# A change to a kernel

A Trainium2 kernel in raw Bass. Each change is traced through the code before it is run; then its result is given, and at the end why.

## The inputs

From the reference program:

~~~python
D_MODEL = 2048
BATCH = 1
SEQ = 512
DEPTH = 1
DEC_BATCH = 8
DEC_SEQ = 8
PAST_LEN = 2048
PAGE_SIZE = 128
ATT_WIDTH = D_MODEL // 2
SSM_WIDTH = D_MODEL - ATT_WIDTH
HEAD_DIM = 128
N_ATT_HEADS = ATT_WIDTH // HEAD_DIM
SSM_GROUP = 16
N_SSM_GROUPS = SSM_WIDTH // SSM_GROUP
SSM_STATE = 64
D_FF = 4 * D_MODEL
Q_BLOCK = 128
ALPHA = (2 * DEPTH) ** 0.25
BETA = (8 * DEPTH) ** -0.25
LN_EPS = 1e-5
N_MOD = 6
IN_COLS = 3 * ATT_WIDTH + N_ATT_HEADS + SSM_WIDTH
SCALE = HEAD_DIM ** -0.5
FORGET_BIAS_LO = 2.0
FORGET_BIAS_HI = 10.0
kernel_name = "fox_s5_parallel_heads_deepnorm_adaln_step"
~~~

The reference program's inputs, by name, type and shape:

~~~text
x_prompt: float32 [1, 512, 2048]
x_sample: float32 [8, 8, 2048]
c_prompt: float32 [1, 2048]
c_sample: float32 [8, 2048]
cache_k: float32 [1, 160, 128, 8, 128]
cache_v: float32 [1, 160, 128, 8, 128]
cache_logf: float32 [1, 160, 128, 8]
state_ssm_re: float32 [1, 8, 64, 64]
state_ssm_im: float32 [1, 8, 64, 64]
page_table: int32 [8, 16]
w_ada: float32 [1, 2048, 12288]
b_ada: float32 [1, 12288]
w_in: float32 [1, 2048, 4104]
b_f: float32 [1, 8]
w_o: float32 [1, 2048, 2048]
a_re: float32 [1, 64, 64]
a_im: float32 [1, 64, 64]
log_dt: float32 [1, 64]
b_re: float32 [1, 64, 64, 16]
b_im: float32 [1, 64, 64, 16]
c_re: float32 [1, 64, 16, 64]
c_im: float32 [1, 64, 16, 64]
d_skip: float32 [1, 64, 16]
w_glu: float32 [1, 64, 16, 32]
b_glu: float32 [1, 64, 32]
ln1_g: float32 [1, 2048]
ln1_b: float32 [1, 2048]
w_up: float32 [1, 2048, 8192]
w_down: float32 [1, 8192, 2048]
ln2_g: float32 [1, 2048]
ln2_b: float32 [1, 2048]
~~~

## The kernel

This version passes the check below. Parts that the changes do not touch are left out, as marked.

~~~python
import math
from contextlib import ExitStack
import concourse.bass as bass
from concourse import mybir
ALU = mybir.AluOpType
ACT = mybir.ActivationFunctionType
AX = mybir.AxisListType
F32 = mybir.dt.float32
F32R = mybir.dt.float32r
I32 = mybir.dt.int32
P = 128
D = 2048
KC = D // P
SEQ = 512
NB = 8
NQ = 8
NS = NB * NQ
# ... lines 18 to 24 left out
PAGES = PAST // PAGE
# ... lines 26 to 31 left out
GP = G // 2
# ... lines 33 to 47 left out
GK = 2
CW = 512
# ... lines 50 to 61 left out
def program(nc, a, o):
    with ExitStack() as ctx:
        base = 16512
        end = 229368
        def at(name, shape, off, dt=F32):
            n = 4
            for s in shape[1:]:
                n *= s
            assert base + off + n <= end, (name, base + off + n, end)
            return nc.alloc_sbuf_tensor_at(name, shape, dt, offset=base + off)
        REUSED = {"page0": ("ada_full0", 176), "page1": ("ada_full1", 176), "page2": ("ada_full2", 176),
# ... lines 73 to 79 left out
                  "D_out": ("v_out", 64), "exp": ("p_T", 32), "pt_t": ("p_t", 32), "pt_ev": ("kout", 8),
                  "o_n": ("kturn", 8), "o_T": ("tokT", 3), "o_ev": ("lfT", 1), "z2": ("lfo", 1),
                  "mix_hi": ("X_re", 16), "mix_lo": ("X_im", 16), "mix_lo_v": ("silu", 1), "x1": ("X_t", 16), "r_hi": ("X_T", 16),
                  "r_lo": ("s_acc", 16), "r_sq": ("S_ev", 16), "y_row": ("y_acc", 16), "y_out": ("gelu", 16),
                  "y_acc2": ("glu", 16), "qz0": ("gain", 1), "qz": ("powers", 1), "draw0": ("bb", 1),
                  "raw_full3": ("k_out", 32), "raw_full4": ("zg_in", 64), "raw_full5": ("adb_full2", 816),
                  "p_sum": ("scT", 1), "selj": ("lf_l", 1), "x1_in": ("wf_in", 16), "g2_in": ("gb_in", 48), "fin_q": ("sig", 16),
# ... lines 87 to 92 left out
        def S(name):
            if name in REUSED:
                name = REUSED[name][0]
            if name not in sems:
                sems[name] = ctx.enter_context(nc.semaphore(name))
            return sems[name]
        pos = [0]
        def const(name, shape, dt=F32):
# ... lines 101 to 103 left out
            t = at(name, shape, pos[0], dt)
            pos[0] += -(-n // 32) * 32
            return t
        W0 = 20224
        ident = const("ident", [P, P])
        diag = const("diag", [P, P])
        scT = const("scT", [P, KC, 32])
# ... lines 111 to 115 left out
        FIN0 = pos[0]
# ... lines 117 to 119 left out
        LOGF0 = pos[0]
# ... lines 121 to 128 left out
        assert pos[0] <= W0, pos[0]
# ... lines 130 to 137 left out
        xsm = at("xsm", [P, KC, 2 * NS], X0 + 65536, F32R)
        R0 = X0 + 73728
        ps = [ctx.enter_context(nc.psum_tensor(f"ps{i}", [P, 512], F32)) for i in range(8)]
# ... lines 141 to 172 left out
        PJ = [("k", AW, 0), ("k", AW + CW, 1), ("q", 0, 0), ("q", CW, 1),
# ... lines 174 to 191 left out
        def split_act(e, g, gl, first, hid):
# ... lines 193 to 195 left out
            nc.scalar.activation(whi[gl % NW][:, :, :], rawt(g)[:, :, :], ACT.Copy).then_inc(S("w_hi"), 1)
# ... lines 197 to 204 left out
        def pe_chunk(e, c, g0, gl0, kinds, nk, hi, lo, sm, free, after=None, need=None, close=True, end=None,
                     tiles=range(TILES), where=bank):
            for gi in range(nk // GK if end is None else end):
                e.wait_ge(S("w_lo"), g0 + gi + 1)
                hw, lw = whi[(gl0 + gi) % NW], wlo[(gl0 + gi) % NW]
                for k2 in range(GK):
                    k = gi * GK + k2
                    for t in tiles:
# ... lines 213 to 216 left out
                        acc = ps[where(t, c)]
# ... lines 218 to 266 left out
        GROUPS = [(t, q) for t in range(NT) for q in range(4)] + [(NT, 0), (NT, 1)]
# ... lines 268 to 286 left out
        def turn_keep(e, t):
            for i, (tt, q) in enumerate(GROUPS):
# ... lines 289 to 296 left out
                nc.scalar.activation(dst, src, ACT.Copy).then_inc(S("a_val"), 1)
        def modulate(e, own, j):
# ... lines 299 to 317 left out
            nc.vector.tensor_tensor(xsm[:, ks, NS:2 * NS], xsv[:, ks, :], xsm[:, ks, 0:NS].bitcast(F32),
                                    ALU.subtract).then_inc(S("m_low"), 1)
        def modulate_high(e, j):
            for k in range(4 * j, 4 * j + 4):
                e.wait_ge(S("m_val"), k + j + 1)
                nc.scalar.activation(xhi[:, k, :], xv[:, k, :], ACT.Copy).then_inc(S("m_hi"), 1)
            e.wait_ge(S("m_val"), 5 * j + 5)
            ks = slice(4 * j, 4 * j + 4)
            nc.scalar.activation(xsm[:, ks, 0:NS], xsv[:, ks, :], ACT.Copy).then_inc(S("m_hi"), 1)
# ... lines 327 to 345 left out
        def turn_cols(e, name, i, shift):
            _, q = GROUPS[i]
# ... lines 348 to 356 left out
        def turn_dst(i, half):
# ... lines 358 to 360 left out
            return xsm[:, 8 * q:8 * q + 8, half * NS:half * NS + NS]
        def turn_src(i):
            t, _ = GROUPS[i]
            return val2[i % 2][:, :].rearrange("p (k n) -> p k n", k=4 if t < NT else 8)
        def turn_act(e, name, i):
            e.wait_ge(S(name + "_val"), NGR + i + 1)
            nc.scalar.activation(turn_dst(i, 0), turn_src(i), ACT.Copy).then_inc(S(name + "_hi"), 1)
# ... lines 368 to 444 left out
        def ada_slot(e, x):
# ... lines 446 to 450 left out
            for q in (2 * ph, 2 * ph + 1) if x < NGP else ():
                g = (n - ADA1) * NGC + q
                e.wait_ge(S(f"adb_full{g % 3}"), ADB0[g % 3] + 16 * (g // 3) + 16)
                for k2 in range(GK):
                    k = q * GK + k2
                    j = k % 4
                    mm = nc.tensor.matmul(ps[5 + n % 2][32 * j:32 * j + 32, :], scT[:, k, :], adr[g % 3][:, k2, :],
# ... lines 458 to 511 left out
        def p_pool(e):
# ... lines 513 to 515 left out
                S("eye16"), 1)
            e.wait_ge(S("usb"), 1)
            for k in range(8):
                e.dma_start(u_d[k * P:k * P + P, :, NCH:NJ], usb[:, k, :, :]).then_inc(S("usb_out"), 16)
            e.wait_ge(S("lfo"), 1)
            e.dma_start(o["logf_prompt"][0, 0].rearrange("(t p) h -> p t h", p=P), lfo[:, 0:NT, :]).then_inc(
                S("lf_out"), 16)
            e.dma_start(o["logf_sample"][0].rearrange("b q h -> (b q) h"), lfo[0:NS, NT, :]).then_inc(S("lf_out"), 16)
            for t in range(NT):
                e.wait_ge(S("kout"), 2 * t + 2)
                e.dma_start(o["k_prompt"][0, 0, t * P:t * P + P].rearrange("s h d -> s (h d)"),
                            kout[t][:, :]).then_inc(S(f"k_out{t % 2}"), 16)
            e.wait_ge(S("lf_out"), 32)
            e.wait_ge(S("usb_out"), 128)
            e.wait_ge(S("k_out0"), 32)
            e.wait_ge(S("k_out1"), 32)
            e.wait_ge(S("bt_in"), 32)
            e.wait_ge(S("gain"), 1)
            sh = [P, GP, GC]
            kr, ki = (prm[:, i, :].unsqueeze(2).to_broadcast(sh) for i in (12, 13))
            for (dst, x1, x2, op) in ((0, 0, 1, ALU.subtract), (1, 1, 0, ALU.add)):
                own(nc.gpsimd.tensor_tensor(bb[:, dst], kr, bt[:, x1], ALU.mult))
                own(nc.gpsimd.tensor_tensor(bbt[:, :, :], ki, bt[:, x2], ALU.mult))
                ins = nc.gpsimd.tensor_tensor(bb[:, dst], bb[:, dst], bbt[:, :, :], op)
                if dst == 0:
                    own(ins)
            ins.then_inc(S("bb"), 1)
            e.wait_ge(S("bb"), 1)
            e.wait_ge(S("powers"), 1)
            e.wait_ge(S("cc"), 2)
            for i in range(2):
                done = ("Y_re", "Y_im")[i]
                for k in range(2):
                    gs = slice(GH * k, GH * k + GH)
                    sh = [P, GH, T, GC]
                    pr, pi = (P9[:, 1:, x, gs].rearrange("p t g -> p g t").unsqueeze(3).to_broadcast(sh)
                              for x in (0, 1))
                    cr, ci = (cc[:, x, gs, :].unsqueeze(2).to_broadcast(sh) for x in (0, 1))
                    y = Y[i][:, gs, 1:, :]
                    nc.gpsimd.tensor_tensor(y, (cr, ci)[i], pr, ALU.mult)
# ... lines 556 to 563 stand in the diff
            e.wait_ge(S("fcum"), 1)
            for t in range(NT):
                nc.tensor.transpose(ps[4][:, 288 + t * H:288 + t * H + H], logf[:, t * P:t * P + P], ident[0:H, 0:H])
            nc.tensor.transpose(ps[4][0:NS, 288 + NT * H:288 + NT * H + H], logf[:, SEQ:], ident[0:H, 0:H]).then_inc(
                S("lfT"), 1)
            def kturns(n):
                t, hh = n // 2, n % 2
                if n >= 2:
                    e.wait_ge(S("kout"), n - 1)
                for b in range(4):
                    mm = nc.tensor.transpose(ps[6 + n % 2][:, b * P:b * P + P],
                                             kT[:, 4 * hh + b, t * P:t * P + P], ident[:, :])
                mm.then_inc(S("kturn"), 1)
            for n in range(NT):
                kturns(n)
            def scores(h):
                for i in range(NT):
                    w = (i + 1) * P
                    if h >= 1:
                        e.wait_ge(S("p_exp"), 4 * (h - 1) + i + 1)
                    nc.tensor.matmul(ps[i][:, 0:w], hsel[:, h, :], nhl[:, 0:w], start=True, stop=True)
                    nc.tensor.matmul(ps[i][:, 0:w], qT[:, h, i * P:i * P + P], kT[:, h, 0:w], start=False, stop=True,
                                     skip_group_check=True).then_inc(S("p_s"), 1)
            def turn(h):
                for i in range(NT):
                    n = 4 * h + i
                    e.wait_ge(S("p_n"), n + 1)
                    if n >= 2:
                        e.wait_ge(S("p_T"), n - 1)
                    for k in range(i + 1):
                        mm = nc.tensor.transpose(ps[4 + i % 2][:, k * P:k * P + P], pb[h % 2][:, i, k * P:k * P + P],
                                                 ident[:, :])
                    mm.then_inc(S("p_t"), 1)
            def values(h):
                e.wait_ge(S("p_T"), 4 * h + 4)
                if h >= 1:
                    e.wait_ge(S("cc"), 2)
                if h >= 2:
                    e.wait_ge(S("p_o"), h - 1)
                if h == 0:
                    e.wait_ge(S("kout"), 2 * NT)
                for k in range(NT):
                    mm = nc.tensor.matmul(ps[6 + h % 2][:, k * P:SEQ], vtok[:, k, h * DH:h * DH + DH],
# ... lines 607 to 612 stand in the diff
            e.wait_ge(S("tok_in"), 48)
            e.wait_ge(S("kout"), NT)
            for i in range(3):
                for b in range(8):
                    mm = nc.tensor.transpose(ps[5 + i][:, b * 64:b * 64 + 64], tok[:, i, b * P:b * P + P],
                                             ident[0:64, 0:64])
                mm.then_inc(S("tokT"), 1)
            e.wait_ge(S("prm_in"), 96)
            e.wait_ge(S("eye16"), 1)
            e.wait_ge(S("lfo"), 1)
            for i in range(2):
                nc.tensor.transpose(ps[4][:, i * 32:i * 32 + 32], prmr[:, i, :], ident[0:GP, 0:GP])
            nc.tensor.matmul(ps[4][:, 64:128], ones[:, :], ldi[:, :], start=True, stop=True)
            nc.tensor.transpose(ps[4][0:32, 256:288], d32i[:, :], ident[0:GP, 0:GP])
            for i in range(2):
                mm = nc.tensor.transpose(ps[4][:, 128 + 8 * i:136 + 8 * i], bgi[:, i, :, :].rearrange("k r e -> k (r e)"),
                                    ident[0:8, 0:8])
            mm.then_inc(S("prm_T"), 1)
            e.wait_ge(S("tok_ev"), 2)
            e.wait_ge(S("usb"), 1)
            for n in range(NT, 2 * NT):
                kturns(n)
            e.wait_ge(S("prm_ev"), 1)
# ... lines 636 to 641 stand in the diff
                    e.wait_ge(S("p_o"), 1)
                    for i in range(2):
# ... lines 644 to 649 stand in the diff
            e.wait_ge(S("w_used"), NGT)
            ada_ready(e)
            own(nc.vector.memset(hsel[:, :, :].bitcast(F32), 0.0))
            for r in (0, 32):
                own(nc.vector.tensor_copy(hsel[r:r + H, :, :],
                                          ident[r:r + H, r:r + H].unsqueeze(2).to_broadcast([H, H, P])))
            own(nc.vector.memset(nhl[:, :].bitcast(F32), 0.0))
            e.wait_ge(S("bf_in"), 48)
            lo = slice(32, 32 + H)
            own(nc.vector.tensor_copy(nhl[0:H, :], nraw[0:H, :]))
            own(nc.vector.tensor_copy(nhl[lo, :], nraw[lo, :]))
            nc.vector.tensor_tensor(nhl[lo, :], nraw[lo, :], nhl[lo, :].bitcast(F32), ALU.subtract).then_inc(
                S("hsel"), 1)
            def turned_rows():
                e.wait_ge(S("lfT"), 1)
                own(nc.vector.tensor_copy(lfo[:, 0:NT, :], ps[4][:, 288:288 + NT * H].rearrange("p (t h) -> p t h", h=H)))
                nc.vector.tensor_copy(lfo[0:NS, NT, :], ps[4][0:NS, 288 + NT * H:288 + NT * H + H]).then_inc(S("lfo"), 1)
                for i, dst in enumerate([qTs, kTs]):
                    e.wait_ge(S("tokT"), i + 1)
                    nc.vector.tensor_scalar(dst[:, :, :], ps[5 + i][:, :].rearrange("p (b n) -> p b n", b=8),
                                            SCALE if i == 0 else 1.0, None, ALU.mult).then_inc(S("tok_ev"), 1)
                e.wait_ge(S("tokT"), 3)
                nc.vector.tensor_copy(usb[:, :, :, :], ps[7][:, :].rearrange("p (k b t) -> p k t b", k=8, b=NB)).then_inc(
                    S("usb"), 1)
                e.wait_ge(S("csum_out0"), 64)
                e.wait_ge(S("csum_out1"), 64)
                e.wait_ge(S("ust_out"), 128)
                prm_rows(e)
            def maxima(h):
                for i in range(NT):
                    n = 4 * h + i
                    e.wait_ge(S("p_s"), n + 1)
                    d = ps[i][:, i * P:i * P + P]
                    own(nc.vector.tensor_tensor(d, d, diag[:, :], ALU.add))
                    nc.vector.tensor_reduce(pmx[:, n:n + 1], ps[i][:, 0:(i + 1) * P], AX.X, ALU.max,
                                            negate=True).then_inc(S("p_mx"), 1)
            def inverses(h):
                for n in range(4 * h, 4 * h + NT):
                    e.wait_ge(S("p_exp"), n + 1)
                    nc.vector.reciprocal(prc[:, n:n + 1], psum_[:, n:n + 1]).then_inc(S("p_sum"), 1)
# ... lines 690 to 705 left out
        def p_act(e):
            def keys(n):
                t, hh = n // 2, n % 2
                e.wait_ge(S("kturn"), n + 1)
                nc.scalar.activation(kout[t][:, hh * 512:hh * 512 + 512], ps[6 + n % 2][:, :], ACT.Copy).then_inc(
# ... lines 711 to 728 left out
            def turned(h, tiles):
                for i in tiles:
                    n = 4 * h + i
                    e.wait_ge(S("p_t"), n + 1)
                    nc.scalar.activation(pT[h % 2][:, 0:i + 1, i * P:i * P + P],
                                         ps[4 + i % 2][:, 0:(i + 1) * P].rearrange("p (k n) -> p k n", n=P),
                                         ACT.Copy).then_inc(S("p_T"), 1)
            exps(0, range(NT))
            shares(0)
            for h in range(H):
# ... lines 739 to 749 left out
                if h == 1:
                    for i in range(2):
                        e.wait_ge(S("c_T"), i + 1)
                        cT = ps[6 + i][:, :].rearrange("p (g c) -> p g c", g=GP)
                        nc.scalar.activation(Y[i][:, :, 0, :], cT, ACT.Copy, scale=(1.0, -1.0)[i])
                        nc.scalar.activation(cc[:, i], cT, ACT.Copy, scale=(1.0, -1.0)[i]).then_inc(S("cc"), 1)
                if h == H - 1:
                    e.wait_ge(S("powers"), 1)
                    nc.scalar.activation(ps[3][:, :], PR[:, :, :, :].rearrange("p i g t -> p (i g t)"), ACT.Copy).then_inc(
                        S("prp"), 1)
                e.wait_ge(S("p_acc"), h + 1)
                nc.scalar.activation(qT[:, h, :], ps[6 + h % 2][:, :], ACT.Copy).then_inc(S("p_o"), 1)
# ... lines 762 to 764 left out
        NX = GP // 2
# ... lines 766 to 788 left out
        cc = at("cc", [P, 2, GP, GC], W0 + 115200)
# ... lines 790 to 812 left out
        gparw = [at(f"gparw{i}", [P, CW], pos[0] + 2048 * i) for i in range(2)]
        assert pos[0] + 4096 <= W0
# ... lines 815 to 817 left out
        GK0 = GW + NX - 2
# ... lines 819 to 833 left out
        def adw_pe(e, g):
# ... lines 835 to 839 left out
            for k2 in range(GK):
                k = q * GK + k2
                j = k % 4
                mm = nc.tensor.matmul(ps[4 + p % 2][32 * j:32 * j + 32, :], scT[:, k, :], adw_buf(g)[:, k2, :],
# ... lines 844 to 854 left out
        def adw_part(e, p):
            e.wait_ge(S("ada_used"), NGC * (p + 1))
            nc.scalar.activation(gparw[p % 2][:, :], ps[4 + p % 2][:, :], ACT.Copy).then_inc(S("ada_g"), 1)
# ... lines 858 to 873 left out
        def s_sp(e):
# ... lines 875 to 889 left out
            e.wait_ge(S("s_acc"), NX)
            e.wait_ge(S("X_im"), NX)
# ... lines 892 to 907 left out
                e.wait_ge(S("y_acc"), 4 * q + 4)
                e.dma_start(zg[:, 2 * q:2 * q + 2, :], zs_d[256 * q:256 * q + 256].rearrange(
                    "(k f) t j -> f k (t j)", f=P)).then_inc(S("zg_in"), 16)
            for b in range(8):
                if b >= 3:
                    e.wait_ge(S("y_acc"), 2 * (b - 2))
                if b == 6:
                    z_load(0)
                for s in range(T):
                    w = (T - 1 - s) * GC
                    e.dma_start(Mb[b % 3][s * GC:s * GC + GC, :, :],
                                kpad_d[8 * b:8 * b + 8, :, w:w + P].rearrange("g c w -> c g w")).then_inc(
                        S(f"M_in{b % 3}"), 16)
                if b == 2:
                    e.wait_ge(S("wbd0"), 2)
                    for r in range(8):
                        for i in range(2):
                            e.dma_start(wbd[r * GC:r * GC + GC, :, i, r * GC:r * GC + GC],
                                        a["w_glu"][0][:, :, i * GC:(i + 1) * GC].rearrange(
                                            "(k r) c e -> r c k e", r=8)[r]).then_inc(S("wbd"), 16)
                if b == 4:
                    z_store(0)
                if b == 6:
                    z_store(1)
            z_load(1)
            z_store(2)
            e.wait_ge(S("h_out"), 3)
            for i, n in enumerate(["ssm_re", "ssm_im"]):
                for k in range(2):
                    e.dma_start(o[n + "_sample"][0, 4 * k:4 * k + 4].rearrange("b (gp r) n -> (b gp) (r n)", r=2),
                                hout[:, i, k, :]).then_inc(S("st_out"), 16)
                e.dma_start(o[n + "_prompt"][0, 0].rearrange("(gp r) n -> gp (r n)", r=2),
                            hout[0:GP, i, 2, :]).then_inc(S("st_out"), 16)
            z_load(2)
            cache_pages(e, (0, 1, 2, 5, 6))
            e.wait_ge(S("y_acc"), 14)
            cache_pages(e, (7,))
            z_store(3)
            z_load(3)
            e.wait_ge(S("y_acc"), 16)
# ... lines 948 to 957 stand in the diff
                e.wait_ge(S("X_re"), b + 1)
                e.wait_ge(S("X_im"), b + 1)
                if b >= 2:
                    e.wait_ge(S("X_T"), b - 1)
                for q in range(2):
                    for i in range(2):
                        mm = nc.tensor.transpose(ps[6 + b % 2][:, (2 * q + i) * P:(2 * q + i + 1) * P],
                                                 Xn[b % 2][:, i, q, :, :].rearrange("p s c -> p (s c)"), ident[:, :])
                mm.then_inc(S("X_t"), 1)
            def inputs(b):
                e.wait_ge(S("X_T"), b + 1)
                if b == 0:
                    e.wait_ge(S("U_in"), 128)
                if b >= 2:
                    e.wait_ge(S("S_ev"), b - 1)
                for q in range(2):
                    for i in range(2):
                        for r in range(2):
                            g = 2 * (2 * b + q) + r
                            mm = nc.tensor.matmul(ps[b % 2][r * 64:r * 64 + 64, (2 * q + i) * NJ:(2 * q + i + 1) * NJ],
                                                  XT[b % 2][:, 2 * q + i, r * 64:r * 64 + 64], U[:, g, :],
                                                  start=True, stop=True)
                mm.then_inc(S("s_acc"), 1)
            turn(0)
            for b in range(NX):
                if b + 1 < NX:
                    turn(b + 1)
                inputs(b)
                if b >= 2:
                    adw_pe(e, GW + b - 2)
                if b in X_TURN:
                    adw_turn(e, X_TURN[b])
            e.wait_ge(S("prm_in"), 160)
            for i in range(2):
                for k in range(2):
                    mm = nc.tensor.transpose(ps[2][:, (2 * i + k) * P:(2 * i + k + 1) * P], h0r[:, i, k, :], ident[:, :])
            mm.then_inc(S("prm_T"), 1)
            e.wait_ge(S("Kbd"), 1)
            e.wait_ge(S("s_prm"), 1)
            e.wait_ge(S("Y_re"), 2)
            e.wait_ge(S("Y_im"), 2)
            for b in range(8):
                if b >= 2:
                    e.wait_ge(S("K_ev"), b - 1)
                for q in range(4):
                    gp = 4 * b + q
                    acc = ps[6 + b % 2]
                    nc.tensor.matmul(acc[0:32, q * P:q * P + P], Kbd[:, 0, gp, :], Y[0][:, gp, 0:T, :], start=True,
                                     stop=False)
                    nc.tensor.matmul(acc[0:32, q * P:q * P + GC], dd[:, gp, :], eye16[:, :], start=False, stop=False,
                                     skip_group_check=True)
                    mm = nc.tensor.matmul(acc[0:32, q * P:q * P + P], Kbd[:, 1, gp, :], Y[1][:, gp, 0:T, :],
                                          start=False, stop=True)
                mm.then_inc(S("K_acc"), 1)
                if b < 7:
                    adw_pe(e, GK0 + 2 * b)
# ... lines 1014 to 1027 stand in the diff
                e.wait_ge(S("hs"), 1)
                for i in range(2):
                    for k in range(2):
                        nc.tensor.transpose(ps[0][:, (2 * i + k) * P:(2 * i + k + 1) * P],
                                            hs[:, i, 4 * k:4 * k + 4, :].rearrange("p b g -> p (b g)"), ident[:, :])
                    mm = nc.tensor.transpose(ps[1][0:GP, i * P:i * P + P], Hst[:, NCH, i, :], ident[:, :])
                mm.then_inc(S("h_T"), 1)
            e.wait_ge(S("Hd"), 4)
            e.wait_ge(S("S_ev"), NX)
            def outputs(b):
                e.wait_ge(S(f"M_in{b % 3}"), 128 * (b // 3) + 128)
                if b >= 2:
                    e.wait_ge(S("gelu"), 2 * b - 2)
                for q in range(4):
                    gp = 4 * b + q
                    acc = [ps[2 + 2 * (b % 2) + r][:, q * NJ:q * NJ + NJ] for r in range(2)]
                    for r in range(2):
                        nc.tensor.matmul(acc[r], Mb[b % 3][:, 2 * q + r, :], U[:, 2 * gp + r, :], start=True,
                                         stop=False)
                    for i in range(2):
                        for r in range(2):
                            rp = slice(r * 64, r * 64 + 64)
                            mm = nc.tensor.matmul(acc[r], Y[i][rp, gp, 1:T + 1, :], Hd[rp, i, gp, :], start=False,
                                                  stop=i == 1)
                            if q == 3 and i == 1:
                                mm.then_inc(S("y_acc"), 1)
            def gates(q):
                e.wait_ge(S("zg_in"), 16 * q + 16)
                if q == 0:
                    e.wait_ge(S("ada_m"), ADA)
                    e.wait_ge(S("wbd"), 256)
                    e.wait_ge(S("D"), B("D") + 1)
                for n in range(4 * q, 4 * q + 4):
                    k, half = n // 2, n % 2
                    if n >= 2:
                        e.wait_ge(S("glu"), n - 1)
                    for i in range(2):
                        mm = nc.tensor.matmul(ps[6 * (n % 2) + i][:, 0:GLN], wbd[:, k, i, :],
                                              zg[:, k, half * GLN:half * GLN + GLN], start=True, stop=True)
                    mm.then_inc(S("glu_acc"), 1)
# ... lines 1068 to 1080 left out
        def s_pool(e):
# ... lines 1082 to 1088 left out
            e.wait_ge(S("s_acc"), NX)
# ... lines 1090 to 1201 left out
        def s_dve(e):
# ... lines 1203 to 1212 left out
            for b in range(2, NX):
# ... lines 1214 to 1229 left out
            e.wait_ge(S("S_ev"), NX)
# ... lines 1231 to 1294 left out
            e.wait_ge(S("s_acc"), NX)
# ... lines 1296 to 1310 left out
            e.wait_ge(S("X_im"), NX)
            V.tensor_copy(hout[:, :, 0:2, :], ps[0][:, :].rearrange("p (i k n) -> p i k n", i=2, k=2)).then_inc(
                S("h_out"), 1)
            V.tensor_copy(hout[0:GP, :, 2, :], ps[1][0:GP, 0:2 * P].rearrange("p (i n) -> p i n", i=2)).then_inc(
                S("h_out"), 2)
            e.wait_ge(S("lf_in"), 16)
            e.wait_ge(S("one"), 1)
            for h in range(H):
                own(V.tensor_tensor_scan(pre[:, h, :], one[:, :], lfr[:, :, h], 0.0, ALU.mult, ALU.add))
            V.tensor_copy(totl[:, :], pre[:, :, PAGE - 1]).then_inc(S("totl"), 1)
            e.wait_ge(S("offs"), B("offs") + 1)
            own(V.tensor_copy(offs[:, :], ps[1][:, 0:H]))
            V.tensor_tensor(pre[:, :, :], offs[:, :].unsqueeze(2).to_broadcast([P, H, PAGE]), pre[:, :, :],
                            ALU.subtract).then_inc(S("D"), 1)
            for n in range(16):
                if n == 12:
                    e.wait_ge(S("y_acc"), 16)
                k, half = n // 2, n % 2
                z = zr[:, k, :, :].rearrange("p t j -> p (t j)")[:, half * GLN:half * GLN + GLN]
                e.wait_ge(S("sig"), n + 1)
                V.scalar_tensor_tensor(z, ps[6 * (n % 2)][:, 0:GLN], bgT[:, 0, k:k + 1], z, ALU.add,
                                       ALU.mult).then_inc(S("glu"), 1)
        def s_act(e):
            p_done(e)
            def state_inputs(b):
                if b == 0:
                    e.wait_ge(S("Y_re"), 2)
                    e.wait_ge(S("Y_im"), 2)
                e.wait_ge(S("s_acc"), b + 1)
                nc.scalar.activation(Sj[:, :, :, 2 * b:2 * b + 2].rearrange("p j i q -> p q i j"),
                                     ps[b % 2][:, 0:4 * NJ].rearrange("p (q i j) -> p q i j", q=2, i=2),
                                     ACT.Copy).then_inc(S("S_ev"), 1)
            for b in range(NX):
                e.wait_ge(S("X_t"), b + 1)
                if b >= 2:
                    e.wait_ge(S("s_acc"), b - 1)
                nc.scalar.activation(XT[b % 2][:, :, :], ps[6 + b % 2][:, :].rearrange("p (q n) -> p q n", q=4),
                                     ACT.Copy).then_inc(S("X_T"), 1)
                if b:
                    state_inputs(b - 1)
                if b in X_PART:
                    adw_part(e, X_PART[b])
# ... lines 1353 to 1360 stand in the diff
                    "p (q w) -> p q w", q=4), ACT.Copy).then_inc(S("K_ev"), 1)
                if b in K_PART:
                    adw_part(e, K_PART[b])
                if b in K_MOD:
                    adw_mod(e, K_MOD[b])
            adw_mod(e, ADA - 2)
            e.wait_ge(S("hst"), B("hst") + 1)
            e.wait_ge(S("K_acc"), 8)
            e.wait_ge(S("k_out"), 32)
            e.wait_ge(S("s_acc"), NX)
            for i in range(2):
                nc.scalar.activation(Hd[:, i, :, 0:NCH].rearrange("p g (a b) -> p g a b", b=2)[:, :, :, 0],
                                     Hst[:, 0:NCH, i, :].rearrange("p (a b) g -> p g a b", b=2)[:, :, :, 0],
                                     ACT.Copy).then_inc(S("Hd"), 1)
            adw_part(e, ADA - 1)
            def sigmoids(q):
                if q == 0:
                    e.wait_ge(S("h_out"), 3)
                for n in range(4 * q, 4 * q + 4):
                    k, half = n // 2, n % 2
                    z = zr[:, k, :, :].rearrange("p t j -> p (t j)")[:, half * GLN:half * GLN + GLN]
                    e.wait_ge(S("glu_acc"), n + 1)
                    nc.scalar.activation(z, ps[6 * (n % 2) + 1][:, 0:GLN], ACT.Sigmoid,
                                         bias=bgT[:, 1, k:k + 1]).then_inc(S("sig"), 1)
            for b in range(16):
                e.wait_ge(S("y_acc"), b + 1)
                zv = Z[:, 8 * (b // 2):8 * (b // 2) + 8, :].rearrange("p (q r) j -> p q r j", r=2)[:, :, b % 2, :]
                nc.scalar.activation(zv, ps[2 + b % 4][:, 0:4 * NJ].rearrange(
                    "p (g j) -> p g j", g=4), ACT.Gelu_apprx_tanh).then_inc(S("gelu"), 1)
                if b == 1:
                    adw_mod(e, ADA - 1)
                if b % 4 == 3 and b >= 7:
                    sigmoids(b // 4 - 1)
            sigmoids(3)
        NPOOL = a["cache_k"].shape[1]
        RING = 12
        KTB = [0, 1, 5, 6]
        PTB = [7, 5]
        KG = PAST // 512
# ... lines 1400 to 1434 left out
        def cache_pages(e, ns):
            loads = page_list()
            e.wait_ge(S("pages_in"), 16)
            for n in ns:
                cache, b, k, _ = loads[n]
# ... lines 1440 to 1453 left out
        def d_pool(e):
# ... lines 1455 to 1467 left out
            own(nc.gpsimd.affine_select(out=cw, in_=cw, compare_op=ALU.is_ge, fill=NEG, base=0,
                                        pattern=[[-32, 4], [-NQ, 2], [-1, NQ]], channel_multiplier=1))
            own(nc.gpsimd.affine_select(out=cw, in_=cw, compare_op=ALU.is_ge, fill=0.0, base=NQ - 1,
                                        pattern=[[32, 4], [NQ, 2], [0, NQ]], channel_multiplier=-1))
            own(nc.gpsimd.affine_select(out=cw, in_=cw, compare_op=ALU.is_ge, fill=0.0, base=0,
# ... lines 1473 to 1496 left out
        def d_pe(e):
# ... lines 1498 to 1542 left out
            def values(b, xs):
# ... lines 1544 to 1550 left out
                def turn_p(k):
                    m = 17 * b + k
                    rows = P if k < PAGES else NQ
                    if m >= 2:
                        e.wait_ge(S("pt_ev"), B("pt_ev") + m - 1)
                    nc.tensor.transpose(ps[PTB[m % 2]][0:rows, 0:P], sc[b % 2][:, k * P:k * P + rows],
                                        ident[:, :]).then_inc(S("pt_t"), 1)
                turn_p(0)
                for k in range(PAGES + 1):
                    m, x = 17 * b + k, xs[k]
                    rows = P if k < PAGES else NQ
# ... lines 1562 to 1565 left out
                    for half in range(2):
                        for j in range(4):
                            h = 4 * half + j
                            mm = nc.tensor.matmul(ps[2][32 * j:32 * j + 2 * NQ, half * P:half * P + P],
                                                  PT[m % 4][0:rows, j, :],
                                                  pg[x % RING][0:rows, h * DH:h * DH + DH], start=k == 0,
# ... lines 1572 to 1595 left out
        def kt_evac(e, i, odd):
            if i >= 2:
                e.wait_ge(S("s_done"), B("s_done") + i - 1)
            for h in range(odd, H, 2):
# ... lines 1600 to 1602 left out
                else:
                    nc.scalar.activation(KT[i % 2][:, h, :], ps[KTB[h % 4]][:, :], ACT.Copy).then_inc(S("kt_a"), 1)
        def d_act(e):
# ... lines 1606 to 1608 left out
            for i in range(NG):
# ... lines 1610 to 1615 left out
                nc.scalar.activation(sc[b % 2][:, i % KG * 512:i % KG * 512 + 512], ps[3 + i % 2][:, :],
                                     ACT.Copy).then_inc(S("s_cp"), 1)
# ... lines 1618 to 1624 left out
        def d_dve(e):
# ... lines 1626 to 1637 left out
            def values(b):
                for k in range(PAGES + 1):
                    m = 17 * b + k
                    rows = P if k < PAGES else NQ
# ... lines 1642 to 1644 left out
                    V.tensor_copy(PT[m % 4][0:rows, :, :], ps[PTB[m % 2]][0:rows, 0:P].rearrange(
# ... lines 1646 to 1685 left out
        xr = [[at(f"xr{i}_{t}", [P, CW], R0 + (49152 + 8192 * i + 2048 * t if t < 2 else
                                               49152 + 6144 * i + 2048 * (t - 2))) for t in range(TILES)]
              for i in range(2)]
        gr = [[at(f"gr{i}_{k}", [P, CW], R0 + 61440 + 4096 * i + 2048 * k) for k in range(2)] for i in range(2)]
        grow = at("grow", [P, D], R0 + 40960)
        AD0 = W0 + (NR + 2 * NW) * SL
        brow = [at(f"brow{i}", [P, D // 2], (LOGF0, pos[0])[i]) for i in range(2)]
        xn2 = at("xn2", [P, D], AD0)
        val2 = [at(f"val2_{i}", [P, CW], (1024, LOGF0 + 4096)[i]) for i in range(2)]
        assert pos[0] + 4096 <= W0
# ... lines 1696 to 1704 left out
        assert pos[0] + 4096 <= W0
        LROW = [at(f"lrow{i}", [P, CW], off) for i, off in enumerate(
            [512, 2560, 4608] + [LOGF0 + 2048 * i for i in range(3)] + [pos[0], pos[0] + 2048])]
# ... lines 1708 to 1722 left out
        WOB = [("o", 8 + n, 96 + 8 * n, 8, n) for n in range(4)]
# ... lines 1724 to 1761 left out
        AFTER_UP = {ch[1] + 1: ch for ch in FN if ch[0] == "up"}
# ... lines 1763 to 1766 left out
        def weight_src(kind, q, x):
            rows = slice(q * GK * P, (q + 1) * GK * P)
            if kind == "o":
                return a["w_o"][0][rows, x * CW:x * CW + CW]
            if kind == "up":
                return a["w_up"][0][rows, x * CW:x * CW + CW]
# ... lines 1773 to 1788 left out
        def stream(e, split, chunks, evac, after=None):
# ... lines 1790 to 1802 left out
        def last_high(e, x):
            e.wait_ge(*raw_count(FG + x))
            e.wait_ge(S("w_used"), FUSED[x])
            nc.scalar.activation(FHI[x][:, :, :], raw[(FG + x) % NR][:, :, :], ACT.Copy).then_inc(S("w_hi"), 1)
# ... lines 1807 to 1879 left out
        def mix_part(i, lo):
# ... lines 1881 to 1887 left out
            dst = xsm[:, 8 * i - 32:8 * i - 24, lo * NS:lo * NS + NS]
# ... lines 1889 to 1891 left out
        def mix_high(e, parts):
            for i in parts:
                dst, src = mix_part(i, 0)
                nc.scalar.activation(dst, src, ACT.Copy).then_inc(S("mix_hi"), 1)
# ... lines 1896 to 1902 left out
        def f_act(e):
# ... lines 1904 to 1907 left out
            def sample_low(ch):
                _, c, g0, ng, n = ch
                e.wait_ge(S("w_used"), g0 + ng)
                nc.scalar.activation(yt[0:NS, NT, n * CW:n * CW + CW], ps[bank_b(4, c)][64:128, :],
                                     ACT.Copy).then_inc(S("half"), 1)
            def evac_o(ch):
                _, c, g0, ng, n = ch
# ... lines 1915 to 1950 left out
            def evac_f(ch):
                kind, c, g0, ng, x = ch
                e.wait_ge(S("w_used"), g0 + ng)
                if kind == "down":
                    e.wait_ge(S("csm_used"), 4 * x[0] + x[1])
                    nc.scalar.activation(csm[:, :], ps[bank(4, c)][64:128, :], ACT.Copy).then_inc(S("half"), 1)
# ... lines 1957 to 1964 left out
                def high(i):
                    e.wait_ge(S("r_sq"), B("r_sq") + 4 * f + i + 1)
                    nc.scalar.activation(rhi[f % 2][:, RT[i], :], rv[f % 2][:, RT[i], :],
                                         ACT.Copy).then_inc(S("r_hi"), 1)
                relu(RT[0])
                nc.scalar.activation(csu[:, :], ps[bank(4, c)][64:128, :], ACT.Copy).then_inc(S("half"), 1)
# ... lines 1971 to 1977 left out
            def split_f(g):
                if g in TURN_AT:
                    f = TURN_AT[g]
                    e.wait_ge(S("rs_T"), f + 1)
                    nc.scalar.activation(rsm[f % 2][:, :, 0:NS], ps[bank(0, up_chunk(f))][:, 0:4 * NS].rearrange(
                        "p (k n) -> p k n", k=4), ACT.Copy).then_inc(S("rs_hi"), 1)
# ... lines 1984 to 1991 left out
            def halves(i, ns):
                for n in ns:
# ... lines 1994 to 1998 left out
                    nc.scalar.activation((csm, csu)[n % 2][:, :], ps[fin_bank(NT, n)][64:128, :],
                                         ACT.Copy).then_inc(S("csf"), 1)
# ... lines 2001 to 2027 left out
        def f_pe(e):
# ... lines 2029 to 2045 left out
            for _, c, g0, ng, n in WOA:
                pe_chunk(e, c, g0, g0, "x", KC, xhi, xlo, xsm, lambda e, t, c=c: free_o(e, t, c, False),
                         need=mixed if n == 0 else None, tiles=TA)
            e.wait_ge(S("mix_lo_v"), B("mix_lo_v") + 6)
            for _, c, g0, ng, n in WOB[:3]:
                pe_chunk(e, c, g0, g0, "x", KC, xhi, xlo, xsm, lambda e, t, c=c: free_o(e, t, c, True), early,
                         tiles=TB, where=bank_b)
            _, c, g0, ng, n = WOB[3]
            pe_chunk(e, c, g0, g0, "x", KC, xhi, xlo, xsm, lambda e, t, c=c: free_o(e, t, c, True), end=ng - NW,
                     tiles=TB, where=bank_b)
            for t in TB:
                acc = ps[bank_b(t, c)]
                for gi in range(ng - NW, ng):
# ... lines 2059 to 2061 left out
                    for k2 in range(GK):
# ... lines 2063 to 2069 left out
                        else:
                            nc.tensor.matmul(acc[:, :], xsm[:, k, :], hw[:, k2, :], start=False, stop=False)
                            mm = nc.tensor.matmul(acc[:, :], xsm[:, k, :], lw[:, k2, :], start=False,
# ... lines 2073 to 2084 left out
            def sample_turn(c):
                _, cu, _, _, f = AFTER_UP[c]
# ... lines 2087 to 2092 left out
            for kind, c, g0, ng, x in FN[:-4]:
# ... lines 2094 to 2100 left out
                if kind == "up":
                    pe_chunk(e, c, g0, g0, "w", KC, xhi, xlo, xsm, free_f, after, turned if x == 0 else None)
# ... lines 2103 to 2134 left out
        def f_dve(e):
# ... lines 2136 to 2202 left out
            def evac_tiles(ch, ts):
                _, c, g0, ng, n = ch
# ... lines 2205 to 2375 left out
        def _(e):
# ... lines 2377 to 2410 left out
        def _(e):
# ... lines 2412 to 2422 left out
            own(nc.gpsimd.affine_select(out=ident[:, :], in_=ident[:, :], compare_op=ALU.is_equal, fill=0.0,
                                        base=0, pattern=[[-1, P]], channel_multiplier=1))
            own(nc.gpsimd.memset(diag[:, :], 0.0))
            own(nc.gpsimd.affine_select(out=diag[:, :], in_=diag[:, :], compare_op=ALU.is_ge, fill=NEG,
# ... lines 2427 to 2429 left out
            own(nc.gpsimd.affine_select(out=lv, in_=lv, compare_op=ALU.is_ge, fill=0.0, base=0,
                                        pattern=[[-PAGES, NB], [-1, PAGES]], channel_multiplier=1))
            own(nc.gpsimd.affine_select(out=lv, in_=lv, compare_op=ALU.is_ge, fill=0.0, base=PAGES - 1,
                                        pattern=[[PAGES, NB], [0, PAGES]], channel_multiplier=-1))
            own(nc.gpsimd.memset(m8[:, :], 1.0))
            own(nc.gpsimd.affine_select(out=m8[:, :], in_=m8[:, :], compare_op=ALU.is_ge, fill=0.0, base=0,
                                        pattern=[[-GC, T]], channel_multiplier=1))
            own(nc.gpsimd.affine_select(out=m8[:, :], in_=m8[:, :], compare_op=ALU.is_ge, fill=0.0, base=GC - 1,
                                        pattern=[[GC, T]], channel_multiplier=-1))
            own(nc.gpsimd.memset(ones[:, :], 1.0))
            own(nc.gpsimd.memset(scT[:, :, :], 0.0))
# ... lines 2441 to 2478 left out
        def evac(c, t, eng, kind, half):
# ... lines 2480 to 2492 left out
            else:
                ins = (nc.scalar.activation(dst, src, ACT.Copy) if eng == "a" else nc.vector.tensor_copy(dst, src))
            ins.then_inc(S(f"out{t}"), 1)
        @block.scalar
        def _(e):
# ... lines 2498 to 2500 left out
            norm_act(e, "a", 1)
            for n in range(ADA1):
                e.wait_ge(S("ada_used"), NGC * (n + 1))
                if n >= 2:
                    e.wait_ge(S("ada_t"), n - 1)
                nc.scalar.activation(gpart[n % 2][:, :], ps[n % 2][:, :], ACT.Copy).then_inc(S("ada_g"), 1)
                if 1 <= n <= TILES:
                    turn_keep(e, n - 1)
                if 2 <= n + 1 < TILES:
                    norm_act(e, "a", n + 1)
                if n >= 5:
                    modulate_high(e, n - 5)
            modulate_high(e, 3)
            own = Own(e, S("act_own"))
            split_act(e, 0, 0, True, None)
            split_act(e, 1, 1, True, None)
            e.wait_ge(S("lg"), 1)
            own(nc.scalar.activation(fcum[:, :], logf[:, :], ACT.Abs))
            nc.scalar.activation(fcum[:, :], fcum[:, :], ACT.Exp, scale=-1.0).then_inc(S("lf_e"), 1)
            e.wait_ge(S("lf_w"), 1)
            nc.scalar.activation(lf2[:, :], lf1[:, :], ACT.Ln).then_inc(S("lf_l"), 1)
            NGT = len(PJ) * NGC
            e.wait_ge(S("fcum"), 1)
            for g in range(NGT + LAG):
                if 6 <= g < NGP + 6 and (g - 6) % 4 == 0:
                    n = ADA1 + (g - 6) // 4
                    e.wait_ge(S("ada_used"), NGC * (n + 1))
                    nc.scalar.activation(gpart[n % 2][:, :], ps[5 + n % 2][:, :], ACT.Copy).then_inc(S("ada_g"), 1)
                if g >= NGC + LAG - 1 and (g - LAG + 1) % NGC == 0:
                    c = (g - LAG + 1) // NGC - 1
                    kind, _, half = PJ[c]
                    if kind == "u" and half == 1:
                        e.wait_ge(S("ust_out"), 64)
                    for t in (1, 3):
                        e.wait_ge(S(f"acc{t}"), c + 1)
                        evac(c, t, "a", kind, half)
                    e.wait_ge(S("w_used"), NGC * (c + 1))
                    if c >= 2:
                        e.wait_ge(S(f"csum_out{c % 2}"), 16 * (c // 2))
# ... lines 2540 to 2545 stand in the diff
            f_act(e)
        @block.tensor
        def _(e):
            e.wait_ge(S("consts"), 1)
            e.wait_ge(S("silu"), 1)
            for k in range(KC):
                mm = nc.tensor.transpose(ps[6][:, k * 16:k * 16 + 9], crow[:, k * P:k * P + P], ident[0:9, 0:9])
            e.wait_ge(S("bada_in"), 16)
            mm = nc.tensor.transpose(ps[7][:, 0:96], badar[:, :], ident[0:96, 0:96])
            mm.then_inc(S("c_turn"), 1)
            e.wait_ge(S("scT"), 1)
            def ada_turn(n):
                e.wait_ge(S("ada_g"), n + 1)
                if n >= 2:
                    e.wait_ge(S("ada_m"), n - 1)
                for b in range(4):
                    mm = nc.tensor.transpose(ps[2 + n % 2][:, b * P:b * P + P], gpart[n % 2][:, b * P:b * P + P],
                                             ident[:, :])
                mm.then_inc(S("ada_t"), 1)
            for n in range(ADA1):
                if n >= 2:
                    e.wait_ge(S("ada_g"), n - 1)
                for q in range(NGC):
                    g = n * NGC + q
                    e.wait_ge(S(ADA_FULL[g % 6]), 16 * (g // 6) + 16)
                    for k2 in range(GK):
                        k = q * GK + k2
                        j = k % 4
                        mm = nc.tensor.matmul(ps[n % 2][32 * j:32 * j + 32, :], scT[:, k, :], (raw + adr)[g % 6][:, k2, :],
                                              start=k < 4, stop=k >= KC - 4)
                    mm.then_inc(S("ada_used"), 1)
                if n >= 1:
                    ada_turn(n - 1)
                if 1 <= n <= TILES:
                    turn_pe(e, "a", xrow[(n - 1) % 2], n - 1)
            ada_turn(ADA1 - 1)
            e.wait_ge(S("wf"), 1)
            for k in range(KC):
                st, en = k == 0, k == KC - 1
# ... lines 2585 to 2590 left out
                nc.tensor.matmul(ps[7][:, 0:2 * NS], wfh[:, k, :], xsm[:, k, :], start=st, stop=False)
                mm = nc.tensor.matmul(ps[7][:, 0:2 * NS], wfl[:, k, :], xsm[:, k, :], start=False, stop=en)
            mm.then_inc(S("f_acc"), 1)
            for c, (kind, _, _) in enumerate(PJ):
# ... lines 2595 to 2597 left out
                pe_chunk(e, c, c * NGC, c * NGC, "x" if kind == "v" else "w", KC, xhi, xlo, xsm, free,
# ... lines 2599 to 2604 left out
        def _(e):
# ... lines 2606 to 2611 left out
            nc.vector.tensor_copy(scT[:, :, 0:9], ps[6][:, 0:KC * 16].rearrange("p (k i) -> p k i", k=KC)[:, :, 0:9]
                                  ).then_inc(S("scT"), 1)
            e.wait_ge(S("scT"), 1)
# ... lines 2615 to 2651 left out
            for g in range(NGT + LAG):
                if g >= 3 and ada_events(g - 3):
                    ada_evac(e, own, ada_events(g - 3))
                if g >= NGC + LAG - 1 and (g - LAG + 1) % NGC == 0:
                    c = (g - LAG + 1) // NGC - 1
                    kind, _, half = PJ[c]
# ... lines 2658 to 2676 left out
def kernel(**inputs):
# ... lines 2678 to 2690 left out
    return tuple(r.results[0][f"out_{name}"] for name, _ in _OUT_SHAPES)
~~~

## The check

Each version is built for the chip and then run in the instruction-level simulator with its race detector on. The run must end, and the outputs must be finite and agree with the reference within bounds. A version can fail by a data race, a semaphore race, a deadlock, NaN or inf, wrong values, a read of memory that it has not written, or a refusal by the build. The simulator fills memory that was never written with NaN and refuses most reads of bytes that still belong to an earlier tile. The race detector takes semaphore waits and drains, with what follows from them, as order. Queue order serves between TensorE's matmuls and transposes, except in the row-tile case below; on another engine it does not order a compute instruction's write after an earlier compute instruction's read, whatever the distance. It also counts as data races, when nothing orders them, two engines on one PSUM bank and 32-partition quadrant, reads included; two matmuls from different row tiles of one tiling mode into one bank and quadrant; and two Pool instructions in which different Q7 cores both read or both write the same 16 partitions, the cores being counted from each operand's start partition. A wait on an engine's compute instruction covers its earlier compute instructions. Most reads of SBUF or PSUM bytes last written under another tensor's name are refused, padding included.

## Change 1, to the kernel above

~~~diff
--- before.py
+++ after.py
@@ -556,8 +556,14 @@
                     own(nc.gpsimd.tensor_tensor(ytmp[:, :, :, :], (ci, cr)[i], pi, ALU.mult))
                     nc.gpsimd.tensor_tensor(y, y, ytmp[:, :, :, :], (ALU.add, ALU.subtract)[i]).then_inc(S(done), 1)
                     e.wait_ge(S(done), k + 1)
+        filla = at("filla", [P, CW], pos[0], F32R)
+        def fill(where, n):
+            for _ in range(n):
+                nc.tensor.matmul(ps[where][:, :], filla[:, 0:P], filla[:, :], start=True, stop=True)
         def p_pe(e):
             ada_ready(e)
+            e.wait_ge(S("filla"), 1)
+            fill(5, 7)
             for t in range(NT):
                 e.wait_ge(S(f"out{t}"), len(PJ))
             e.wait_ge(S("csum"), len(PJ))
@@ -607,6 +613,7 @@
                                           pT[h % 2][:, k, k * P:SEQ], start=k == 0, stop=k == NT - 1,
                                           skip_group_check=True)
                 mm.then_inc(S("p_acc"), 1)
+            fill(3, 9)
             e.wait_ge(S("hsel"), 1)
             scores(0)
             scores(1)
@@ -636,6 +643,8 @@
             for h in range(H):
                 if 1 <= h < H - 1:
                     scores(h + 1)
+                if h == 1:
+                    fill(4, 16)
                 turn(h)
                 if h == 1:
                     e.wait_ge(S("c_raw"), 256)
@@ -644,6 +653,8 @@
                         for k in range(4):
                             mm = nc.tensor.transpose(ps[6 + i][:, k * P:k * P + P], craw[:, i, k, :], ident[:, :])
                         mm.then_inc(S("c_T"), 1)
+                    e.wait_ge(S("p_T"), 8)
+                    fill(5, 10)
                 values(h)
         def p_dve(e):
             own = owns["dve"]
@@ -948,10 +959,6 @@
             cache_pages(e, (3, 4, 8))
             e.wait_ge(S("zg_in"), 64)
             e.wait_ge(S("st_out"), 96)
-        fillr = at("fillr", [P, CW], W0 + 73728, F32R)
-        def fill_state(where, n):
-            for _ in range(n):
-                nc.tensor.matmul(ps[where][:, :], fillr[:, 0:P], fillr[:, :], start=True, stop=True)
         def s_pe(e):
             p_done(e)
             def turn(b):
@@ -1014,14 +1021,10 @@
                     adw_pe(e, GK0 + 2 * b + 1)
                 if b in K_TURN:
                     adw_turn(e, K_TURN[b])
-            e.wait_ge(S("S_ev"), NX)
-            e.wait_ge(S("fillr"), 1)
-            fill_state(1, 24)
             e.wait_ge(S("adx_full"), 64)
             e.wait_ge(S("scan_end"), B("scan_end") + 1)
             for g in range(GR, GR + 4):
                 adw_pe(e, g)
-            fill_state(1, 16)
             e.wait_ge(S("ada_g"), ADA - 1)
             e.wait_ge(S("ada_m"), ADA - 1)
             def states():
@@ -1353,8 +1356,6 @@
                 if b in X_MOD:
                     adw_mod(e, X_MOD[b])
             state_inputs(NX - 1)
-            nc.scalar.activation(fillr[:, :], scT[:, :, :].rearrange("p k i -> p (k i)"), ACT.Copy).then_inc(
-                S("fillr"), 1)
             for b in range(8):
                 e.wait_ge(S("K_acc"), b + 1)
                 nc.scalar.activation(Kst[:, 4 * b:4 * b + 4, :], ps[6 + b % 2][0:32, :].rearrange(
@@ -2540,6 +2541,8 @@
                     nc.scalar.activation(csum[c % 2][:, :], ps[bank(4, c)][64:128, :], ACT.Copy).then_inc(S("half"), 1)
                 if 2 <= g < NGT:
                     split_act(e, g, g, g < NW, None)
+            nc.scalar.activation(filla[:, :], scT[:, :, :].rearrange("p k i -> p (k i)"), ACT.Copy).then_inc(
+                S("filla"), 1)
             p_act(e)
             s_act(e)
             d_act(e)
~~~

### Trace

1. Hunks in order.
 - p section: new SBUF name `filla`, `[P, CW]` F32R at `pos[0]`, 2048 bytes per partition. `fill` issues closed matmuls.
 - `p_pe` start: wait `filla` >= 1, then 7 matmuls into `ps[5]`, now ahead of the `out{t}` and `csum` waits.
 - Before `scores(0)`: 9 into `ps[3]`.
 - h == 1, before `turn(1)`: 16 into `ps[4]`.
 - h == 1, after `c_T`: wait `p_T` >= 8, then 10 into `ps[5]`.
 - `s_pe`: `fillr`, its 40 matmuls into `ps[1]` and the waits `S_ev` >= NX and `fillr` >= 1 go.
 - `s_act`: the `fillr` copy goes.
 - Scalar block: a copy from `scT` into `filla`, incrementing `filla` by one, after the projection loop.

2. Legality. `scT` is `[P, KC, 32]`, so 16*32 = 512 columns, matching `filla`. ACT reads and writes SBUF. The matmul takes `filla[:, 0:P]` as a 128-column stationary and 512 columns moving, both F32R, giving 512 fp32, one bank. Each has start and stop set, so no group stays open. All of `filla` is written before `filla` >= 1.

3. Is `scT` complete and ordered for ACT? Pool zeroes it and DVE writes columns 0:9 before `scT` rises. PE waits `scT` >= 1 before the first ada matmul, and ACT waited on `ada_used`, which PE increments. All 32 columns are written and finite, and the copy is ordered through PE.

4. Space. `filla` ends at `pos[0]` + 2048. The later `assert pos[0] + 4096 <= W0` keeps that inside the gap if `pos[0]` only grows, as `const` makes it. The offset 20224 is not reached.

5. Who else uses those bytes? `gparw[0]` sits at `pos[0]`, 2048 bytes, and is written in `s_act` by `adw_part`. If `pos[0]` is unchanged, that write must follow every `filla` read. The last read is `fill(5, 10)` in `p_pe`. `adw_part` waits `ada_used` >= NGC*(p+1), whose last increments come from `adw_pe` in `s_pe`, later on the same PE queue. Matmuls complete in program order, so that increment covers the fills. `gparw[0]` is written whole under its own name before its turn reads it. Any earlier or p-phase tile at `pos[0]` would be in left-out lines; none is printed there before `filla`.

6. `fill(5, 7)`: who may still use bank 5? The ada partials use `ps[5 + n % 2]`, read by ACT into `gpart` inside its loop, while `filla` is incremented after the whole loop. A wait on an ACT instruction covers its earlier ones, so those reads are closed. ACT's evacuations of tiles 1, 3 and the half of tile 4 are also covered. Could a DVE evacuation still read bank 5, since `out{t}` is awaited only afterwards? That needs `bank(t, c)` to be 5 for t in 0, 2, 4. The `bank` definition is left out. The projection shares banks 5 and 6 with ada accumulation in flight, so it cannot also put tiles there during those chunks. For chunks after the ada slots the printed lines do not say. No conflict is shown.

7. Can the `filla` wait deadlock? ACT's loop needs `acc`, `w_used`, `ada_used` (PE, already issued before `p_pe`), `csum_out`, `ust_out` and, in `split_act`, the weight loads' `raw_full`. Nothing printed in it needs a `p_pe` signal. The copy comes before `p_act`, so it is reached.

8. `fill(3, 9)`. PE has by then passed `out{t}` >= len(PJ) for every tile and `csum`, so all projection readers are finished whichever bank they used. `kturns(0..3)` are on banks 6 and 7, and the `lfT` turns on bank 4. Then `scores(0)` with i = 3 opens `ps[3]` with start=True on the same engine, overwriting the filler. `p_s` comes only from those later matmuls, so no reader sees filler.

9. `fill(4, 16)` at h = 1. Last foreign reads of bank 4: `lfT` columns (closed by `lfo` >= 1), the prm turns (`prm_ev` >= 1), and `turned(0)` tiles 0 and 2. `values(0)` executed `e.wait_ge(S("p_T"), 4)` before this point, covering all four tiles. `turn(1)` then rewrites `ps[4]`, and `p_t` rises only after. Live data in bank 4 is none.

10. `fill(5, 10)`. `turn(1)` put tiles 1 and 3 in bank 5; ACT reads them as `p_T` 6 and 8. The new wait of 8 covers both. Does it block something ACT needs first? Both `c_T` increments are issued before it, and `values(1)` would wait for 4*1+4 = 8 anyway. The tok turn in `ps[5]` was read under `tok_ev` >= 2. Next use is `turn(2)` tile 1, same queue. Even the `cc` wait follows unchanged.

11. Removed `S_ev` >= NX in `s_pe`. It guarded `ps[1]`, read by ACT in `state_inputs(15)`. The next printed write there is `states()`, into `ps[0]` and `ps[1]`. Is the read still ordered? ACT issues `state_inputs(NX - 1)` before the K evacuations, and PE waits `K_ev` >= 1 at b = 2 and >= 6 at b = 7, all ahead of the removed lines. So PE already knows that read is finished. The S_ev wait before `outputs` also stays. `ps[0]`, read at b = 14, is covered the same way.

12. Removed `fillr` bytes at W0 + 73728: no printed reader uses that name, and removing a write of those bytes adds no conflict on them. The semaphore: one name goes, one comes. Part of REUSED is left out, so whether another name counts from `fillr` is not visible.

13. Banks against `p_dve` and Pool: `maxima` touches banks 0 to 3 after `p_s`. At `fill(3, 9)` no `p_s` has been issued, so DVE is not in bank 3. At h = 1 `maxima` for h = 2 runs on 0 to 3 while the fills are in 4 and 5. All fill matmuls use the full 128 rows, so row tiles bring no new conflict between them.

14. Weighing. No step shows a failure. The riskiest new access is `fill(5, 7)` ahead of the `out{t}` waits; `e.wait_ge(S("filla"), 1)` closes its ACT readers, leaving only the unprinted bank map. Second is the hidden occupancy of `pos[0]`. The forecast is that the version passes.

Verdict before the run: it passes the check (chance of passing: 82 in 100).

### Result

The version passed the check.

## Why change 1 passed

A near version failed with a data race:

~~~text
RaceCondition: Single-core race (core 0)
WRITE(cc_151) without proper synchronization with prior op READ(xsm_82) which is PE instruction #2566, but this WRITE is only synchronized with PE instructions through #2552.
Prior Instruction I-12068 :  PE Matmult out=[dt.float32@ps5_set:[[512, 128], [1, 512]]] in=[dt.float32r@xsm_82_set:[[2048, 128], [1, 512]], dt.float32r@xsm_82_set:[[2048, 128], [1, 128]]] start_tensor_calc=True stop_tensor_calc=True tile_size=(128, 128) tile_position=(0, 0) 
Current Instruction I-6556 : ACT Activation out=[dt.float32@cc_151_set:[[1024, 128], [1, 512]]] in=[dt.float32@ps6_set:[[512, 128], [1, 512]], 0, 1, 0] func=ActivationFunctionType.Copy  update:S[cc]++1
~~~

From that version to this one:

~~~diff
--- before.py
+++ after.py
@@ -557,10 +557,11 @@
                     nc.gpsimd.tensor_tensor(y, y, ytmp[:, :, :, :], (ALU.add, ALU.subtract)[i]).then_inc(S(done), 1)
                     e.wait_ge(S(done), k + 1)
+        filla = at("filla", [P, CW], pos[0], F32R)
         def fill(where, n):
-            rows = xsm[:, 0:4, :].rearrange("p k i -> p (k i)")
             for _ in range(n):
-                nc.tensor.matmul(ps[where][:, :], xsm[:, 0, :], rows, start=True, stop=True)
+                nc.tensor.matmul(ps[where][:, :], filla[:, 0:P], filla[:, :], start=True, stop=True)
         def p_pe(e):
             ada_ready(e)
+            e.wait_ge(S("filla"), 1)
             fill(5, 7)
             for t in range(NT):
@@ -2541,4 +2542,6 @@
                 if 2 <= g < NGT:
                     split_act(e, g, g, g < NW, None)
+            nc.scalar.activation(filla[:, :], scT[:, :, :].rearrange("p k i -> p (k i)"), ACT.Copy).then_inc(
+                S("filla"), 1)
             p_act(e)
             s_act(e)
~~~

The fragile place is what the fills read. `fill(5, 10)` comes after the `mm.then_inc(S("c_T"), 1)` pair, so `e.wait_ge(S("c_T"), i + 1)` on ACT does not cover it, and ACT may write `Y` and `cc` while those matmuls still read.

In the near version they read `xsm`. The message shows the `cc` write from `ps6`, which is the i = 0 copy, synchronized with PE only through #2552 while the last read is #2566. The 14 instructions between fit four transposes for i = 1 plus ten fills, so the pair is likely `fill(5, 10)`. The race report itself shows that `cc` overlies bytes of `xsm`; `X0` is not printed.

Now the operand is `filla` at `pos[0]`. The later `assert pos[0] + 4096 <= W0` keeps it under `W0`, and `cc` starts at `W0 + 115200`, so no overlap remains to order. The deciding rule, from the check's text and the message, is that a semaphore wait on an engine's compute instruction covers that instruction and its earlier compute instructions, not later ones.

The bytes' next printed user is `gparw[0]`. ACT writes it in `s_act` behind `e.wait_ge(S("X_t"), b + 1)`, which PE raises after every fill. `e.wait_ge(S("filla"), 1)` orders the only `filla` write before the reads. The output side of `fill(5, 10)` is closed by `e.wait_ge(S("p_T"), 8)`.

On a chip. No chip run of this version is shown, and a pass in the simulator leaves that open.

The trace in hindsight. The forecast was right. Step 5 decided it: it asked who else uses the bytes at `pos[0]` and ordered `gparw[0]` after the last fill. Steps 9 and 10 closed the output banks 4 and 5.



The trace never noted that `fill(5, 10)` lies outside what `c_T` covers while ACT writes `cc`; it ranked `fill(5, 7)` riskiest instead, and the near run shows the input side mattered. Step 6 rested on the unprinted `bank` map and a guess about shared banks; step 5 on unprinted tiles, step 12 on the unprinted rest of `REUSED`. The pass settles all three doubts for the checker. Removing `S_ev` in step 11 is closed by the earlier `K_ev` waits.

To carry over. When filler matmuls are added after a semaphore increment, find which writes on other engines that increment releases, and check that none of them overlies the filler's input bytes. Checking only the output bank misses this.
